# A change to a kernel

A Trainium2 kernel in raw Bass. Each change is traced through the code before it is run; then its result is given, and at the end why.

## The inputs

From the reference program:

~~~python
D_MODEL = 1024
BATCH = 1
SEQ = 512
DEPTH = 1
GRID_W = 64
POOL_WINDOWS = (2, 4, 8, 16)
POOL_WIDTH = D_MODEL // 2
POOL_GROUP = POOL_WIDTH // len(POOL_WINDOWS)
ATTN_HEADS = 8
HEAD_DIM = (D_MODEL // 2) // ATTN_HEADS
ATTN_WIDTH = ATTN_HEADS * HEAD_DIM
MIX_WIDTH = POOL_WIDTH + ATTN_WIDTH
WIN_ROWS_MAX = 8
WIN_COLS = 16
N_EXPERTS = 16
EC_CAPACITY = 2
D_EXPERT = 2 * D_MODEL
PLE_DIM = 256
RMS_EPS = 1e-6
DEPTH_2 = 2
N_A_LAYERS = DEPTH_2 // 2
N_B_LAYERS = DEPTH_2 - N_A_LAYERS
EPS = 1e-6
CHUNK = 128
A_WIDTH = 2 * D_MODEL
A_GROUP_WIDTH = 256
A_GROUPS = A_WIDTH // A_GROUP_WIDTH
HEAD_DIM_2 = 128
DILATED_GROUPS = ((128, 1), (512, 4), (2048, 16))
N_GROUPS = len(DILATED_GROUPS)
Q_HEADS_PER_GROUP = D_MODEL // HEAD_DIM_2
KV_HEADS_PER_GROUP = 2
Q_PER_KV = Q_HEADS_PER_GROUP // KV_HEADS_PER_GROUP
N_Q_HEADS = N_GROUPS * Q_HEADS_PER_GROUP
N_KV_HEADS = N_GROUPS * KV_HEADS_PER_GROUP
B_WIDTH = Q_HEADS_PER_GROUP * HEAD_DIM_2
BAND = 128
def setup_inputs(seed=0):
    out = dict(first_inputs(seed))
    for name, value in second_inputs(seed + 1).items():
        if name != "x":
            out[name + "_2"] = value
    return out
def setup_inputs(seed=0):
    import zlib
    import numpy as np
    out = dict(_drawn_inputs(seed))
    spreads = {}
    factors = {'norm_mix': 4.053,
     'pool_scale': 4.054,
     'q_norm': 8.0,
     'k_norm': 8.0,
     'rpb': 5.334,
     'norm_ffn': 4.328,
     'norm_ple': 8.0,
     'norm_ple_post': 6.953,
     'a_ada_b_2': 8.0,
     'a_norm_g_2': 6.822,
     'a_sgu_g_2': 8.0,
     'a_b_spatial_2': 8.0,
     'kv_ada_b_2': 8.0,
     'kv_norm_g_2': 8.0,
     'k_norm_g_2': 8.0,
     'b_ada_b_2': 8.0,
     'b_norm_g_2': 8.0,
     'b_q_norm_g_2': 8.0}
    for name, (base, spread) in spreads.items():
        noise = np.random.default_rng([zlib.crc32(name.encode()), seed]).standard_normal(out[name].shape)
        drawn = base * np.exp(spread * noise) if base else spread * noise
        out[name] = __import__('jax').numpy.asarray(drawn.astype(out[name].dtype))
    for name, factor in factors.items():
        out[name] = (out[name] * factor).astype(out[name].dtype)
    return out
~~~

## The kernel

This version passes the check below. Parts that the changes do not touch are left out, as marked.

~~~python
from contextlib import ExitStack
import numpy as np
import concourse.bass as bass
from concourse import mybir
P = 128
D = 1024
KD = D // P
S = 512
NT = S // P
HD1, H1 = 64, 8
ROWS, COLS = 8, 64
WIN = 16
NE, CAP, F = 16, 64, 2048
# ... lines 14 to 17 left out
SLAB = 2048
SLAB_E = 2 * SLAB
SLABS_E = 12
RING_E = 9
TURN = 3
ADDS = 8 * NE
# ... lines 24 to 37 left out
def grid_constants():
    i = np.arange(P)
    ident = np.eye(P, dtype=np.float32)
# ... lines 41 to 51 left out
    early = np.concatenate([ident, blocks, jmod, stack], axis=1)
# ... lines 53 to 59 left out
    wins = np.concatenate([window(1, (0, 1, 2)), window(0, (0, 1)), window(3, (2, 3)), ident], axis=1)
# ... lines 61 to 69 left out
def bass_kernel(nc, a, out):
# ... lines 71 to 77 left out
    with ExitStack() as ctx:
# ... lines 79 to 82 left out
        RAW = [at(f"raw{i}", 16 + 8 * i, [P, SLAB]) for i in range(RING)]
        WHI = [at(f"w_hi{i}", 48 + 16 * i, [P, SLAB], F32R) for i in range(2)]
        WLO = [at(f"w_lo{i}", 56 + 16 * i, [P, SLAB], F32R) for i in range(2)]
# ... lines 86 to 89 left out
        E_PLACES = (172, 206.84375, 32, 16, 48, 112, 64, 140, 96)
        WE = [at(f"w_expert{i}", kb, [P, SLAB_E]) for i, kb in enumerate(E_PLACES)]
# ... lines 92 to 109 left out
        XE = at("chosen", 128, [P, KD // 2, P])
        XG = at("gathered_rows", 130, [P, 512])
        HT = at("hidden_t", 188, [P, KD, P])
        GSIL = at("gate_silu", 197, [P, D])
        HR = at("hidden_rows", 197, [P, D])
# ... lines 115 to 123 left out
        PROJ_HI = at("w_proj_hi", 96, [P, SLAB], F32R)
        PROJ_LO = at("w_proj_lo", 104, [P, SLAB], F32R)
        PTOK = at("p_tok", 104, [P, NT, 256])
        WORK = [at(f"topk_work{i}", 132 + 2 * i, [NE, S]) for i in range(2)]
        MASK = at("topk_mask", 136, [NE, S])
        TIES = at("rank_ties", 128, [P, S])
        ABOVE = at("rank_above", 132, [P, SLAB])
        WR = at("w_router_sb", 194.5, [P, KD, P // 4])
        FOLD = at("router_fold", 195.5, [P, NE])
        AFF = at("affinity", 192.5, [P, NT, NE + 1])
        POS = at("position", 193, [P, NT, NE + 1])
# ... lines 135 to 156 left out
        CE = at("const_early", 201, [P, 3 * P + CAP])
# ... lines 158 to 162 left out
        ident, blocks64, jmod = CE[:, 0:P], CE[:, P:2 * P], CE[:, 2 * P:3 * P]
# ... lines 164 to 194 left out
        stream, n_of, before = [], {"W": [], "A": []}, {}
# ... lines 196 to 212 left out
        def tm_slabs(w, k0=0, cols=2, c0=0):
            return [[slab("W", tm_src(w, k0 + 4 * s, c0 + 512 * h)) for s in range(2)] for h in range(cols)]
# ... lines 215 to 262 left out
        def note_norm(k):
# ... lines 264 to 266 left out
            for kc in range(KD):
                if k == 0 and kc == 6:
                    note(("cols",), "dve")
# ... lines 270 to 306 left out
        for h in range(2):
            for t in range(NT):
                note(("wout", h, t), "dve")
                for u in ((), (0,), (1,), (2, 3))[t] if h else ():
                    note(("turn", u, 0), "act")
                    note(("turn", u, 1), "dve")
# ... lines 313 to 405 left out
                note(("q2ss", 0, 0), "act", 2)
            for key in ends_in(u - 1) if u else []:
                if key[0] == "q2":
                    note(("q2ss",) + key[1:], "act", 2)
            if u == 18:
                note(("nm_t",), "dve", 2)
            if u == 19:
                note(("l_t",), "dve", 2)
            if u == 20:
                note(("dilated",), "dve", 2)
            if u:
                note(("t", u - 1), "act", 5)
            for key in ends_in(u):
                note_chunk(key)
            if u:
                note(("o", u - 1), "o", 6 + (u - 1) % 2)
        note_chunk(("z", 4))
        note(("w_t",), "dve", 2)
        note(("w_d",), "dve", 5)
        note_chunk(("z", 5))
        Z_STEPS = (3, 3, 3, 3, 2, 2, 0, 0)
        for h in range(H2):
            note(("comb", h), "dve", 3 + h % 2)
            count["lo"] += 1
            if h == 2:
                note_chunk(("z", 6))
            if h == 5:
                note_chunk(("z", 7))
        ring[0] = 5
        for h in range(2):
            for t in range(NT):
                note(("bo", h, t), "dve")
        def bank(key):
            return PS[fills[key][3]]
        def fill_no(key):
            return fills[key][0] + 1
        PS = [ctx.enter_context(nc.psum_tensor(f"bank{i}", [P, 512], F32)) for i in range(8)]
        def sem(name):
# ... lines 444 to 449 stand in the diff
        f_hi, f_lo = sem("split_hi"), sem("split_lo")
        freed = {"act": sem("bank_read_by_act"), "dve": sem("bank_read_by_dve"), "lo": f_lo,
                 "head": sem("head_scaled"), "o": sem("outputs_copied")}
        ada_fold = sem("ada_folded")
        s_const, s_rows, s_x = sem("consts_loaded"), sem("rows_loaded"), [sem(f"x_loaded{t}") for t in range(NT)]
        s_wins, s_ga, s_wp, s_cnt = sem("windows_loaded"), sem("gate_a_bias"), sem("w_pool_loaded"), sem("counts_loaded")
        s_rpb, s_pad, s_bias = sem("rpb_loaded"), sem("rpb_zeroed"), sem("bias_loaded")
        s_init, s_cols, s_csil, s_cexp = sem("dve_init"), sem("cols_ready"), sem("c_silu"), sem("c_exp")
        n_sq, n_ms, n_sqrt, n_rstd, n_xn, n_xa = (sem(x) for x in ("norm_sq", "norm_ms", "norm_sqrt", "norm_rstd", "norm_x", "norm_x_act"))
        h_sq, h_rec = sem("head_sq"), sem("head_rec")
        p_step = sem("pool_step")
        a_nm, a_exp, a_rr, a_nrm = sem("neg_max"), sem("exp_done"), sem("row_rec"), sem("probabilities")
        s_grow, s_late, s_wr, s_p, s_wz = sem("gain_row"), sem("late_loaded"), sem("router_loaded"), sem("p_loaded"), sem("router_padded")
        r_used, k_step, k_exp = sem("router_step"), sem("topk_step"), sem("router_exp")
        s_xr, s_shift = sem("rows_rooted"), sem("logits_shifted")
        x_upd = sem("x_updated")
        s_store = sem("stored")
        m_x, m_xt, m_s, m_h, m_c = (sem(x) for x in ("e_gathered", "e_chosen_turned", "e_sel_turned", "e_hidden_turned", "e_combined"))
        v_silu, v_xg, v_xe, v_st, v_ht, v_y = (sem(x) for x in ("e_silu", "e_rows", "e_chosen", "e_sel_t", "e_hidden_t", "e_y"))
        d_selg, d_sel, d_cur, d_hid, d_add = (sem(x) for x in ("e_selg", "e_sel", "e_cur", "e_hidden", "e_added"))
        g_small, s_ws, s_bs, s_gb = sem("gmlp_step"), sem("w_spatial_loaded"), [sem("b_spatial0"), sem("b_spatial1")], sem("gate_b_bias")
        c_step, c_exp = sem("merge_step"), sem("merge_exp")
        c_mid, d_own, d_dil = sem("merge_sum"), sem("own_rows_weighed"), sem("dilated_rows_weighed")
        kv_full, b_full = sem("kv_norm_scaled"), sem("b_norm_scaled")
        used_by, halves = {}, [0]
        def tm_used(ws, key):
            halves[0] += 1
            used_by[ws[0]] = (half_used, halves[0])
            used_by[ws[1]] = (filled, fill_no(key))
        for i, w in W_IN.items():
            used_by[w] = (filled, fill_no(("in", 2 * i + 1)))
        tm_used(W_V[0], ("v", 3))
        for h in range(2):
            tm_used(W_OUT[h], ("wout", h, 3))
        used_by[W_PROJ] = (filled, fill_no(("proj", 1, 3)))
        for h in range(2):
            tm_used(W_PGATE[h], ("pgate", h, 3))
        for h in range(4):
# ... lines 488 to 511 left out
        def down_slab(i):
            return 2 * (i % 2) + i // 2
        def e_last(kb):
            last = NE * SLABS_E - 1
            return last - (last - E_PLACES.index(kb)) % RING_E + 1
# ... lines 517 to 531 left out
        n_half, n_half_ms = sem("norm_first_half"), sem("norm_first_half_ms")
# ... lines 533 to 563 left out
        LGX = at("logits_x", 193.5, [P, NT, NE])
# ... lines 565 to 567 left out
        M8 = FSM[0:NE, 32:40]
        RANK_GE, RANK_GT, RANK_EQ, RANK = FSM[:, 40:44], FSM[:, 44:48], FSM[:, 48:52], FSM[:, 52:56]
        k_rank, k_rank_sum = sem("rank_counted"), sem("rank_summed")
        ONEROW = bass.AP(ONES.ap().tensor, ONES.ap().offset, [[ONES.ap().ap[0][0], NE], [0, S]])
        V_NORMED = 7
        e_sq, v_sq, g_act, x_mul, s_ada, g_mul = sem("e_sq"), sem("v_sq"), sem("gmlp_act"), sem("x_mul"), sem("ada_scaled"), sem("gated_values")
# ... lines 574 to 586 left out
        def _(sp):
# ... lines 588 to 603 left out
                sp.dma_start(raw3(n, src.shape[1]), src).then_inc(loaded[slot(n)], 16)
            wg, wu = (a[x][0].rearrange("e (s p k) f -> e s p (k f)", p=P, k=2) for x in ("w_gate", "w_up"))
            wd = a["w_down"][0].rearrange("e (s p k) d -> e s p (k d)", p=P, k=4)
            def load_expert(e, i, place):
                src = (wg, wu)[i // 4][e, i % 4] if i < 8 else wd[e, down_slab(i - 8)]
                sp.dma_start(WE[place][:, :], src).then_inc(e_loaded[place], 16)
            for n in range(1, N_E - 1):
                load(n)
                if n == 4:
                    sp.dma_start(CW[:, :], c_wins).then_inc(s_wins, 16)
                if n == 10:
                    load_expert(0, 1, 1)
            sp.wait_ge(filled, fill_no(("ot1", 3)))
            sp.dma_start(PTOK[:, :, :], a["p"][0, 0].rearrange("(t p) d -> p t d", p=P)).then_inc(s_p, 16)
            sp.dma_start(CL[:, :], c_late).then_inc(s_late, 16)
            sp.dma_start(QGS, c_steep).then_inc(s_late, 16)
            sp.wait_ge(filled, fill_no(("pool", 3)))
            sp.dma_start(GROW[:, :], bc(a["norm_ffn"], 0, D)).then_inc(s_grow, 16)
            sp.wait_ge(s_wz, 1)
            sp.dma_start(WR[:, :, 0:NE], a["w_router"][0].rearrange("(k p) e -> p k e", p=P)).then_inc(s_wr, 16)
            load(N_E - 1)
            for g in range(RING_E):
                if g == 1:
                    continue
                if g == 2:
                    for n in (N_E - 3, N_E - 2):
                        _, kind, i = stream[n]
                        sp.wait_ge(lo_ready, i + 1) if kind == "W" else sp.wait_ge(ada_fold, fold_done(i))
                if g == 3:
                    _, kind, i = stream[N_E - 4]
                    sp.wait_ge(lo_ready, i + 1) if kind == "W" else sp.wait_ge(ada_fold, fold_done(i))
                    sp.wait_ge(lo_ready, W_PROJ + 1)
                if g == 4:
                    sp.wait_ge(*used_by[W_OUT[1][0]])
                if g == 5:
                    sp.wait_ge(filled, fill_no(("wout", 1, 3)))
                if g == 7:
                    sp.wait_ge(filled, fill_no(("logits",)))
# ... lines 642 to 653 stand in the diff
                _, kind, i = stream[n]
                if n < N_E + RING:
                    sp.wait_ge(e_used, e_last(16 + 16 * (slot(n) // 2)))
                if n == N_E + RING:
                    sp.wait_ge(e_used, e_last(140))
                    sp.dma_start(GROW_E[:, :], bc(a["norm_ple_post"], 0, D)).then_inc(s_grow, 16)
                if kind == "W" and i == W_AV[0][0]:
                    sp.wait_ge(d_add, ADDS)
                    sp.dma_start(WS_IN[:, :, :], a["a_w_spatial_2"][0].rearrange("g t s -> t g s")).then_inc(s_ws, 16)
                    sp.dma_start(GATE_A[:, :], bc(a["a_ada_b_2"], 2 * D, D)).then_inc(s_ga, 16)
                    sp.dma_start(GATE_B[:, :], bc(a["b_ada_b_2"], 2 * D, D)).then_inc(s_gb, 16)
                if kind == "W" and i in W_AU:
                    g = W_AU.index(i)
                    if g >= 2:
                        sp.wait_ge(freed["dve"], fills[("am", g - 2, 1)][2])
                    sp.dma_start(BS[g % 2][:, :], bc(a["a_b_spatial_2"], g * P, P)).then_inc(s_bs[g % 2], 16)
                load(n)
            rows_out = out[0].rearrange("(t p) d -> p t d", p=P)
            sp.wait_ge(x_upd, 28)
            sp.dma_start(rows_out[:, :, 0:512], X[:, :, 0:512]).then_inc(s_store, 16)
            for t in range(NT):
                sp.wait_ge(x_upd, 29 + t)
                sp.dma_start(rows_out[:, t, 512:D], X[:, t, 512:D]).then_inc(s_store, 16)
            sp.wait_ge(s_store, 16 * (NT + 1))
        @block.gpsimd
        def _(pool):
            nc.gpsimd.memset(RPB[:, :, :], 0.0).then_inc(s_pad, 1)
            pool.wait_ge(s_pad, 1)
            pool.dma_start(RPB[:, :, WIN:WIN + 31], a["rpb"][0]).then_inc(s_rpb, 16)
            pool.wait_ge(s_rpb, 16)
            for r in range(ROWS):
                pool.dma_start(bass.AP(rpb_wide.tensor, r * H1 * ROWS * 63, [[ROWS * 63, H1], [1, ROWS * 63]]),
                               RPB[:, r:r + ROWS, :].rearrange("h k j -> h (k j)")).then_inc(s_rpb, 16)
            pool.dma_start(rpb_wide[ROWS * H1 * ROWS * 63:].rearrange("(a b) -> a b", a=1), RPB[0:1, 0, 0:16]).then_inc(s_rpb, 16)
            pool.wait_ge(s_rpb, 16 * (ROWS + 2))
            pool.wait_ge(filled, fill_no(("in", 4)))
            for half in range(2):
                pool.dma_start(BIAS[half * 64:(half + 1) * 64, :, :].rearrange("p k j -> p (k j)"),
# ... lines 692 to 735 left out
        def _(pe):
# ... lines 737 to 748 left out
            def keep_busy(key, n):
                before_ = fills[key][4]
                pe.wait_ge(freed[fills[before_][1]], fills[before_][2])
                for _ in range(n):
                    nc.tensor.transpose(bank(key)[:, 0:P], ident, ident)
            def norm_by_tiles(k):
                banks = {}
                def turn(chunks, t):
                    pe.wait_ge(*rows_scaled(k, t, chunks[0] // 4))
                    for kc in chunks:
                        if t == 0:
                            banks[kc] = begin(("norm", k, kc))
                        last = nc.tensor.transpose(banks[kc][:, t * P:(t + 1) * P], XNORM[k][:, t, kc * P:(kc + 1) * P], ident)
                        if t == NT - 1:
                            last.then_inc(filled, 1)
                for t in range(NT - 1):
                    for chunks in (range(0, 4), range(4, KD)):
                        turn(chunks, t)
                    if t:
                        keep_warm(banks[0], NT - 1, 10 if t == 1 else 4)
                for chunks in (range(0, 4), range(4, KD)):
                    turn(chunks, NT - 1)
            def keep_warm(b, t, n):
                for _ in range(n):
                    nc.tensor.transpose(b[:, t * P:(t + 1) * P], ident, ident)
            def norm(k):
                banks = []
                for chunks in (range(0, 4), range(4, KD)) if k in (3, 4) else (range(0, 6), range(6, KD)):
                    for t in range(NT):
                        pe.wait_ge(*rows_scaled(min(k, 4), t, chunks[0] // 4))
                        for kc in chunks:
                            if t == 0:
                                banks.append(begin(("norm", k, kc)))
                            last = nc.tensor.transpose(grid_tile(banks[kc], t) if k == 0 else banks[kc][:, t * P:(t + 1) * P],
                                                       XNORM[k][:, t, kc * P:(kc + 1) * P], ident)
                            if t == NT - 1:
                                last.then_inc(filled, 1)
                    if k == 0 and chunks[0] == 0:
                        pe.wait_ge(s_rows, 16 * (len(COL_ROWS) + 2))
                        b = begin(("cols",))
                        nc.tensor.transpose(b[:, 0:NCOL], ROWS_IN[0:NCOL, :], ident[0:NCOL, 0:NCOL]).then_inc(filled, 1)
# ... lines 790 to 792 left out
            def fm_chunk(w, c, key, ah, al, f0=None):
                hi, lo = slab_ready(w)
                b = begin(key)
                for kc in range(KD):
                    if f0 is not None:
                        pe.wait_ge(f_lo, f0 + kc + 1)
                    cols = slice(kc * 256 + c * P, kc * 256 + (c + 1) * P)
                    mm(b[:, :], hi[:, cols], ah[:, kc, :], start=(kc == 0), stop=False)
                    mm(b[:, :], hi[:, cols], al[:, kc, :], start=False, stop=False)
                    last = mm(b[:, :], lo[:, cols], ah[:, kc, :], start=False, stop=(kc == KD - 1))
                last.then_inc(filled, 1)
            def tm_unit(ws, keys, ah, al, f0=None, halves=(0, 1), between=None, ahead=None, by_chunks=False):
                banks = []
                for s in range(2):
# ... lines 807 to 821 left out
                    for t in range(NT):
# ... lines 823 to 827 left out
                        for k in range(4):
# ... lines 829 to 833 left out
                            first, final = s == 0 and k == 0, s == 1 and k == 3
                            mm(b[:, :], a_hi, hi[:, r], start=first, stop=False)
# ... lines 836 to 872 left out
            def first_chunks():
                w = W_IN[HEADS1[0] // 2]
                banks = {}
                def products(c, kc, weights, x, start=False, stop=False):
                    cols = slice(kc * 256 + c * P, kc * 256 + (c + 1) * P)
                    return mm(banks[c][:, :], weights[:, cols], x[:, kc, :], start=start, stop=stop)
# ... lines 879 to 904 left out
            def in_step(s):
# ... lines 906 to 908 left out
                cols = slice(kc * 256 + j % 2 * P, kc * 256 + (j % 2 + 1) * P)
                mm(b[:, :], hi[:, cols], AH[:, kc, :], start=(kc == 0), stop=False)
                mm(b[:, :], hi[:, cols], AL[:, kc, :], start=False, stop=False)
                last = mm(b[:, :], lo[:, cols], AH[:, kc, :], start=False, stop=(kc == KD - 1))
# ... lines 913 to 917 left out
            for i in range(N1 + 1):
# ... lines 919 to 933 left out
                for x in range(2):
                    if i:
# ... lines 936 to 938 left out
                        for k in range(len(kts)):
                            last = nc.tensor.transpose(b[:, k * P:(k + 1) * P], SP1[2 * ((i - 1) % 2) + x][:, k * P:(k + 1) * P],
                                                       ident)
# ... lines 942 to 963 left out
            def turn_rows(t):
                pe.wait_ge(*rows_scaled(1, t))
                for x in range(2):
                    b = begin(("turn", t, x))
                    for k in range(4):
                        last = nc.tensor.transpose(b[:, k * P:(k + 1) * P], XNORM[1][:, t, (4 * x + k) * P:(4 * x + k + 1) * P],
                                                   ident)
# ... lines 971 to 974 left out
            for h in range(2):
# ... lines 976 to 978 left out
                if h == 0:
                    pe.wait_ge(s_p, 16)
                    for c in range(2):
                        b = begin(("pt", c))
                        for t in range(NT):
                            last = nc.tensor.transpose(b[:, t * P:(t + 1) * P], PTOK[:, t, c * P:(c + 1) * P], ident)
# ... lines 985 to 987 left out
            for t in range(NT):
# ... lines 989 to 992 left out
                pe.wait_ge(freed["act"], fills[("turn", t, 0)][2])
                pe.wait_ge(freed["dve"], fills[("turn", t, 1)][2])
# ... lines 995 to 1002 left out
            def projected(h, t):
                b = begin(("proj", h, t))
                for k in range(2):
                    r = slice(k * D + h * 512, k * D + (h + 1) * 512)
                    p_h, p_l = PH[:, k, t * P:(t + 1) * P], PL[:, k, t * P:(t + 1) * P]
                    mm(b[:, :], p_h, hi[:, r], start=(k == 0), stop=False)
                    mm(b[:, :], p_h, lo[:, r], start=False, stop=False)
                    last = mm(b[:, :], p_l, hi[:, r], start=False, stop=(k == 1))
                last.then_inc(filled, 1)
            projected(0, 0)
            b = begin(("logits_t",))
            for t in range(NT):
                if t == 0:
                    pe.wait_ge(freed["act"], fills[("logits",)][2])
                last = mm(b[:, t * NE:(t + 1) * NE], LGT[:, t * P:(t + 1) * P], FOLD[:, :], start=True, stop=True)
            last.then_inc(filled, 1)
            projected(0, 1)
            pe.wait_ge(k_step, 5)
            b = begin(("aff_b",))
            for t in range(NT):
                last = nc.tensor.transpose(b[:, t * P:(t + 1) * P], column_of(AFF, t, 0, P), ident)
            last.then_inc(filled, 1)
            b = begin(("aff_t",))
            for t in range(NT):
                last = nc.tensor.transpose(b[0:NE, t * P:(t + 1) * P], AFF[:, t, 0:NE], ident)
            last.then_inc(filled, 1)
            for i in range(2, 2 * NT):
                projected(i // NT, i % NT)
            def turn_ranks():
                b = begin(("pos_t",))
                for i, (rows, n) in enumerate(((MASK, 1), (WORK[1], 2))):
                    pe.wait_ge(k_step, 5 + 16 + n)
                    for t in range(NT):
                        last = nc.tensor.transpose(b[:, (i * NT + t) * NE:(i * NT + t + 1) * NE], rows[:, t * P:(t + 1) * P],
                                                   ident[0:NE, 0:NE])
                last.then_inc(filled, 1)
            def gather():
                for t in range(NT):
                    for x in range(2):
# ... lines 1042 to 1049 stand in the diff
            def turn_selection():
                for t in range(NT):
                    last = nc.tensor.transpose(PS[7][:, t * P:(t + 1) * P], SELG[:, t, :], ident)
                last.then_inc(m_s, 1)
            def turn_hidden(half):
                for j in range(4):
                    cols = HR[:, half * 512:(half + 1) * 512].rearrange("p (c k) -> p k c", k=4)[:, j, :]
                    last = nc.tensor.transpose(PS[half][:, j * P:(j + 1) * P], cols, ident)
                last.then_inc(m_h, 1)
            def expert_in(place, k, b0):
                for n in range(2):
                    for x in range(2):
                        c0 = k % 2 * F + x * D + n * 512
                        last = mm(PS[b0 + n][HALF[x], :], XE[:, k % 4, HALF[k // 4]], WE[place][:, c0:c0 + 512],
# ... lines 1064 to 1069 stand in the diff
                    for x in range(2):
                        c0 = k * D + x * 512
                        last = mm(PS[4][HALF[x], :], HT[:, 4 * q + k, HALF[half]], WE[place][:, c0:c0 + 512],
                                  start=(i == 0 and k == 0), stop=(i == 7 and k == 3), skip_group_check=True)
                if i % 2:
                    last.then_inc(e_used, 1)
            def combine(t, base_):
                if t:
                    pe.wait_ge(d_add, base_ + 2 * t)
                for x in range(2):
                    mm(PS[6 + x][:, :], SELT[HALF[x], t * P:(t + 1) * P], Y[HALF[x], :], start=True, stop=True
                       ).then_inc(m_c, 1)
            pe.wait_ge(freed["act"], fills[("proj", 1, 0)][2])
            pe.wait_ge(d_sel, 1)
# ... lines 1084 to 1101 stand in the diff
                        expert_out(g % RING_E, n - 16)
                    if n == 0 and not first:
                        pe.wait_ge(v_y, e)
                        pe.wait_ge(v_st, e)
                    if 1 <= n <= 4 and not first:
                        combine(n - 1, e * 8 - 8)
                    if n == 5 and first:
                        turn_ranks()
                    if n == 9:
                        if first:
                            pe.wait_ge(freed["dve"], COUNT_BEFORE_E["dve"])
                        else:
                            pe.wait_ge(d_add, e * 8)
                        pe.wait_ge(d_selg, e + 1)
                        turn_selection()
                    if n == 15:
                        pe.wait_ge(d_sel, e + 2)
                        gather()
                        for half in range(2):
# ... lines 1121 to 1127 stand in the diff
                for i_e in range(1, TURN + 1):
# ... lines 1129 to 1135 stand in the diff
                       ).then_inc(m_c, 1)
            def x_turned(chunks):
                for t in range(NT):
                    pe.wait_ge(d_add, ADDS - 8 + max(4, 2 * t + 2))
                    for kc in chunks:
                        b = begin(("norm", 2, kc)) if t == 0 else bank(("norm", 2, kc))
                        last = nc.tensor.transpose(b[:, t * P:(t + 1) * P], X[:, t, kc * P:(kc + 1) * P], ident)
                        if t == NT - 1:
                            last.then_inc(filled, 1)
            def first_gates():
                banks = []
                for s in range(2):
                    w = W_PGATE[0][s]
                    hi, lo = w_hi(w), w_lo(w)
                    pe.wait_ge(hi_ready, w + 1)
                    for n, (x, weights) in enumerate(((AH, hi), (AH, lo), (AL, hi))):
                        if n == 1:
                            pe.wait_ge(lo_ready, w + 1)
                        for kc in range(4 * s, 4 * s + 4):
                            if n != 1:
                                pe.wait_ge(f_lo if n else f_hi, 18 + kc + 1)
                            for t in range(NT):
                                key = ("pgate", 0, t)
                                if s == 0 and n == 0 and kc == 0:
                                    banks.append(begin(key, ends_next=False))
                                last = mm(banks[t][:, :], x[:, kc, t * P:(t + 1) * P], weights[:, kc % 4 * 512:(kc % 4 + 1) * 512],
                                          start=(s == 0 and n == 0 and kc == 0), stop=(n == 2 and kc == KD - 1))
                                if n == 2 and kc == KD - 1:
                                    ends(key)
                                    last.then_inc(filled, 1)
                        if s == 0 and n == 0:
                            x_turned(range(4, KD))
                    if s == 0:
                        last.then_inc(half_used, 1)
            x_turned(range(0, 4))
            for h in range(2):
                if h == 0:
                    first_gates()
                else:
                    tm_unit(W_PGATE[h], [("pgate", h, t) for t in range(NT)], AH, AL)
                if h == 0:
                    pe.wait_ge(s_ws, 16)
                    for i in range(2):
                        b = begin(("ws", i))
                        for g in range(4):
                            last = nc.tensor.transpose(b[:, g * P:(g + 1) * P], WS_IN[:, 4 * i + g, :], ident)
# ... lines 1182 to 1212 left out
            def first_keys():
                hi, lo = slab_ready(W_K[0])
                banks = {}
                for n in range(KD + 2):
                    if n < KD:
                        pe.wait_ge(f_lo, 50 + n + 1)
                    for c, kc in ((0, n), (1, n - 2)):
# ... lines 1220 to 1223 left out
                        cols = slice(kc * 256 + c * P, kc * 256 + (c + 1) * P)
                        mm(banks[c][:, :], hi[:, cols], BH[:, kc, :], start=(kc == 0), stop=False)
                        mm(banks[c][:, :], hi[:, cols], BL[:, kc, :], start=False, stop=False)
                        last = mm(banks[c][:, :], lo[:, cols], BH[:, kc, :], start=False, stop=(kc == KD - 1))
# ... lines 1228 to 1257 left out
            for t in range(NT):
                b = begin(("v0", t))
                for c in range(KV2):
                    last = nc.tensor.transpose(b[:, c * P:(c + 1) * P], VF[:, c, t * P:(t + 1) * P], ident)
# ... lines 1262 to 1273 left out
            def chunk_step(key, kc):
# ... lines 1275 to 1277 left out
                cols = slice(kc * 256 + j % 2 * P, kc * 256 + (j % 2 + 1) * P)
                mm(b[:, :], hi[:, cols], AH[:, kc, :], start=(kc == 0), stop=False)
                mm(b[:, :], hi[:, cols], AL[:, kc, :], start=False, stop=False)
                last = mm(b[:, :], lo[:, cols], AH[:, kc, :], start=False, stop=(kc == KD - 1))
# ... lines 1282 to 1284 left out
            def rows_turned(key, src):
                b = begin(key)
                for t in range(NT):
                    last = nc.tensor.transpose(b[0:H2, t * P:(t + 1) * P], src[:, t * H2:(t + 1) * H2], ident)
                last.then_inc(filled, 1)
            def rows_back(key, srcs):
                b = begin(key)
                for i, src in enumerate(srcs):
                    for t in range(NT):
                        last = nc.tensor.transpose(b[:, (i * NT + t) * H2:(i * NT + t + 1) * H2], src[:, t * P:(t + 1) * P],
                                                   ident[0:H2, 0:H2])
                last.then_inc(filled, 1)
            pe.wait_ge(freed["act"], fills[("v0", 3)][2])
            for u in range(NU + 1):
                if u < NU:
                    d, t, h, keys, n = pair2(u)
                    b = begin(("s", u))
                    for x in range(2):
                        pe.wait_ge(freed["head"], fills[("q2", 2 * d, h + x)][2])
                        for k, (kg, kt) in enumerate(keys if d else keys[:1]):
                            cols = P if d else n
                            last = mm(b[:, x * 256 + k * P:x * 256 + k * P + cols], QB[kg][:, h + x, t * P:(t + 1) * P],
                                      K2[:, kg, h // 4, kt * P:kt * P + cols], start=True, stop=True)
# ... lines 1308 to 1320 left out
                if u:
# ... lines 1322 to 1324 left out
                    for x in range(2):
                        for k in range(len(keys)):
                            last = nc.tensor.transpose(b[:, x * 256 + k * P:x * 256 + (k + 1) * P],
                                                       SP2[2 * ((u - 1) % 2) + x][:, k * P:(k + 1) * P], ident)
# ... lines 1329 to 1350 left out
            def merged(h):
# ... lines 1352 to 1354 left out
                for d in range(2):
                    for t in range(NT):
                        last = mm(tile_of(b[:, :], d, t), O2[d][:, h, t, :], ident, is_transpose=True,
# ... lines 1358 to 1370 left out
        def _(act):
# ... lines 1372 to 1375 left out
            def split_upto(w_last):
                while split_at[0] <= w_last:
# ... lines 1378 to 1382 left out
                    nc.scalar.copy(w_hi(w)[:, :], RAW[slot(n)][:, :]).then_inc(hi_ready, 1)
# ... lines 1384 to 1426 left out
            def norm_hi(k, chunks=range(KD)):
                for kc in chunks:
# ... lines 1429 to 1445 left out
            def attention1():
                for i in range(N1 + 1):
                    j = ended_in(i - 1)
                    if j is not None and j < 4:
                        nc.scalar.copy(UP[:, j, 8:8 + S].rearrange("p (r c) -> p c r", r=ROWS),
# ... lines 1451 to 1459 left out
                    if i:
                        n = item1(i - 1)[4]
                        for x in range(2):
                            b = take(("a1t", i - 1, x))
                            nc.scalar.copy(PT1[x][:, 0:n], b[:, 0:n]).then_inc(freed["act"], 1)
# ... lines 1465 to 1492 left out
            for t in range(NT):
                nc.scalar.copy(V1[:, t, :], take(("v", t))[:, :]).then_inc(freed["act"], 1)
# ... lines 1495 to 1501 left out
            split_upto(W_OUT[0][1] + 1)
            for c in range(2):
                split_hi(("pt", c), PH[:, c, :])
            split_upto(W_OUT[1][1] + 1)
            def turned_rows(t):
                if t == 0:
                    act.wait_ge(f_lo, f[0])
                if t >= 2:
                    act.wait_ge(r_used, t - 1)
                nc.scalar.copy(XT4[t % 2 * 2], take(("turn", t, 0))[:, :]).then_inc(freed["act"], 1)
            for t in range(NT):
                act.wait_ge(freed["dve"], fills[("wout", 1, t)][2])
                if t:
                    act.wait_ge(n_sq, 4 + t)
                square_row(1, t, JUNK_MIX[:, :])
                if t:
                    turned_rows(t - 1)
            turned_rows(NT - 1)
            roots(1)
            nc.scalar.copy(LGT, take(("logits",))[:, :]).then_inc(freed["act"], 1)
            tables(ACT.Exp)
            act.wait_ge(s_shift, 1)
            nc.scalar.activation(LGX[:, :, :], LGX[:, :, :], ACT.Exp).then_inc(k_exp, 1)
            act.wait_ge(n_rstd, small_step(1, 0))
            for t in range(NT):
                act.wait_ge(filled, fill_no(("turn", t, 1)))
                nc.scalar.activation(XNORM[1][:, t, :], XNORM[1][:, t, :], ACT.Identity, scale=RSTD[:, t:t + 1]).then_inc(s_xr, 1)
            for h in range(2):
                for t in range(NT):
                    nc.scalar.copy(E_[:, t, h * 512:(h + 1) * 512], take(("proj", h, t))[:, :]).then_inc(freed["act"], 1)
            def square_ple(t):
                act.wait_ge(freed["act"], fills[("proj", 1, t)][2])
                if t:
                    act.wait_ge(e_sq, t)
                nc.scalar.activation(JUNK[:, :], E_[:, t, :], ACT.Square, accum_out=ESS[:, t:t + 1]).then_inc(e_sq, 1)
            def rows_in(n):
                act.wait_ge(m_x, n)
                nc.scalar.copy(XG[:, :], PS[5][:, :]).then_inc(v_xg, 1)
            def chosen_out(n):
# ... lines 1541 to 1548 stand in the diff
            act.wait_ge(e_sq, NT)
            with act.Fori(0, NE) as e:
                act.wait_ge(e_used, e * SLABS_E + 4)
                for h in range(2):
                    nc.scalar.activation(GSIL[:, h * 512:(h + 1) * 512], PS[h][:, :], ACT.Silu).then_inc(v_silu, 1)
                act.wait_ge(m_s, e + 1)
                nc.scalar.copy(SELT[:, :], PS[7][:, :]).then_inc(v_st, 1)
                rows_in(e + 2)
                for h in range(2):
# ... lines 1558 to 1564 stand in the diff
            split_upto(W_PGATE[0][0])
            norm_hi(2, range(0, 4))
            split_upto(W_PGATE[0][1])
            norm_hi(2, range(4, KD))
            act.wait_ge(d_add, ADDS)
            for t in range(NT):
                square_row(2, t, XNORM[2][:, t, :])
            roots(2)
            act.wait_ge(k_step, 25)
            nc.scalar.activation(ERSTD, ESS, ACT.Sqrt).then_inc(k_exp, 1)
            tables(ACT.Sigmoid)
            for h in range(2):
                split_upto(W_PGATE[h][1] + 1)
                for t in range(NT):
                    i = 4 * h + t
                    b = take(("pgate", h, t))
                    if i >= 2:
                        act.wait_ge(x_upd, i - 1)
                    if i == 0:
                        act.wait_ge(n_rstd, small_step(2, 0))
                    nc.scalar.activation(SQ[i % 2][:, :], b[:, :], ACT.Sigmoid, scale=RSTD[:, t:t + 1]).then_inc(freed["act"], 1)
                    if h == 1:
                        act.wait_ge(x_upd, t + 1)
                        square_half(3, t, 0, SSH).then_inc(n_half, 1)
                    if h == 1 and t:
                        act.wait_ge(x_upd, 4 + t)
                        square_half(3, t - 1, 1, SS).then_inc(n_sq, 1)
            tables(ACT.Sqrt)
            act.wait_ge(x_upd, 8)
            square_half(3, NT - 1, 1, SS).then_inc(n_sq, 1)
            roots(3)
            act.wait_ge(n_rstd, small_step(3, 0))
            for x in range(2):
                for t in (1, 3):
                    nc.scalar.activation(XNORM[3][:, t, half(x)], X[:, t, half(x)], ACT.Identity, scale=RSTD[:, t:t + 1]
                                         ).then_inc(n_xa, 1)
            norm_full(3)
            split_upto(W_AV[0][1])
            tables(ACT.Gelu_apprx_tanh)
# ... lines 1604 to 1637 left out
            for kc in range(KD):
                b = take(("norm", 4, kc))
                scaled(b[:, :], NORM_MUL[4](kc), NORM_ADD[4](kc), kv_full)
                nc.scalar.copy(XT[:, kc, :], b[:, :]).then_inc(freed["act"], 1)
# ... lines 1642 to 1648 left out
            for c in range(KV2):
                nc.scalar.copy(VF[:, c, :], take(("vf", c))[:, :]).then_inc(freed["act"], 1)
# ... lines 1651 to 1657 left out
            for t in range(NT):
                nc.scalar.copy(V2[:, 1:3, t, :], take(("v12", t))[:, :].rearrange("p (g d) -> p g d", g=2)
# ... lines 1660 to 1662 left out
            for t in range(NT):
                nc.scalar.copy(V2[:, 0, t, :], take(("v0", t))[:, 0:256]).then_inc(freed["act"], 1)
# ... lines 1665 to 1677 left out
            for u in range(NU + 1):
# ... lines 1679 to 1687 left out
                if u:
# ... lines 1689 to 1694 left out
                    nc.scalar.copy(PT2[(u - 1) % 2][:, :].rearrange("p (x n) -> p x n", x=2)[:, :, 0:n],
# ... lines 1696 to 1724 left out
            for h in range(H2):
# ... lines 1726 to 1732 left out
                nc.scalar.copy(BH[:, h, :], FULL[h % 2][:, :]).then_inc(f_hi, 1)
# ... lines 1734 to 1736 left out
        def _(dve):
# ... lines 1738 to 1885 left out
            nc.vector.tensor_copy(PCOL[:, 0:NCOL], take(("cols",))[:, 0:NCOL]).then_inc(freed["dve"], 1)
# ... lines 1887 to 1948 left out
            nc.vector.tensor_reduce(FOLD[:, :], ident.rearrange("p (j e) -> p e j", j=4)[:, 0:NE, :], AX.X, ALU.add
# ... lines 1950 to 1952 left out
            def turned_rows(t):
                if t >= 2:
                    dve.wait_ge(r_used, t - 1)
                nc.vector.tensor_copy(XT4[t % 2 * 2 + 1], take(("turn", t, 1))[:, :]).then_inc(freed["dve"], 1)
# ... lines 1957 to 1979 left out
            lg = b[:, 0:NT * NE].rearrange("p (t e) -> p t e", e=NE)
            dve.wait_ge(n_rstd, small_step(1, 0))
            tt(LGX[:, :, :], lg, spread(RSTD, NE), ALU.mult).then_inc(freed["dve"], 1)
# ... lines 1983 to 1985 left out
            tt(LGX[:, :, :], LGX[:, :, :], spread(RMX, NE), ALU.subtract).then_inc(s_shift, 1)
# ... lines 1987 to 1991 left out
            tt(AFF[:, :, 0:NE], LGX[:, :, :], spread(RRC, NE), ALU.mult).then_inc(k_step, 1)
# ... lines 1993 to 2019 left out
            for r in range(CAP // 8):
                left = WORK[r % 2][:, :] if r else take(("aff_t",))[0:NE, :]
# ... lines 2022 to 2033 left out
            nc.vector.tensor_copy(POS[:, :, 0:NE], b[:, 0:NT * NE].rearrange("p (t e) -> p t e", e=NE)).then_inc(k_step, 1)
            dve.wait_ge(k_step, n + 3)
            tt(POS[:, :, 0:NE], b[:, NT * NE:2 * NT * NE].rearrange("p (t e) -> p t e", e=NE), POS[:, :, 0:NE], ALU.mult
# ... lines 2037 to 2043 left out
            def hidden(e):
                dve.wait_ge(e_used, e * SLABS_E + 8)
                for h in range(2):
                    dve.wait_ge(v_silu, e * 2 + (h + 1))
                    r = slice(h * 512, (h + 1) * 512)
                    tt(HR[:, r], GSIL[:, r], PS[2 + h][:, :], ALU.mult).then_inc(d_hid, 1)
# ... lines 2050 to 2052 left out
            dve.wait_ge(m_x, 1)
            select_inputs(lambda t: POS[:, t, 1:2])
            hidden(0)
            with dve.Fori(1, NE) as e:
# ... lines 2057 to 2066 left out
                dve.wait_ge(m_x, e + 1)
                select_inputs(lambda t: POSN[:, t:t + 1])
                for j in range(8):
                    add_combined(j, e * 8 - 8, PS[6 + j % 2])
                hidden(e)
            for j in range(8):
                add_combined(j, 8 * NE - 8, PS[j])
# ... lines 2074 to 2267 left out
~~~

## The check

Each version is built for the chip and then run in the instruction-level simulator with its race detector on. The run must end, and the outputs must be finite and agree with the reference within bounds. A version can fail by a data race, a semaphore race, a deadlock, NaN or inf, wrong values, a read of memory that it has not written, or a refusal by the build. The simulator fills memory that was never written with NaN and refuses most reads of bytes that still belong to an earlier tile.

## Change 1, to the kernel above

~~~diff
--- before.py
+++ after.py
@@ -444,6 +444,7 @@
             return ctx.enter_context(nc.semaphore(name))
         loaded = [sem(f"slab_loaded{i}") for i in range(RING)]
         hi_ready, lo_ready = sem("w_hi_ready"), sem("w_lo_ready")
+        e_half = sem("expert_half_slab_used")
         half_used, e_used = sem("first_slab_used"), sem("expert_slab_used")
         e_loaded = [sem(f"expert_loaded{i}") for i in range(RING_E)]
         filled = sem("bank_filled")
@@ -642,12 +643,16 @@
                 if g == 8:
                     sp.wait_ge(filled, fill_no(("proj", 1, 3)))
                 load_expert(0, g, g)
+            for x in range(2):
+                sp.wait_ge(e_half if x == 0 else e_used, 1)
+                sp.dma_start(WE[0][:, x * SLAB:(x + 1) * SLAB], wd[0, down_slab(RING_E - 8)][:, x * SLAB:(x + 1) * SLAB]
+                             ).then_inc(e_loaded[0], 16)
             with sp.Fori(0, NE // TURN) as turn:
-                for q in range(TURN * SLABS_E):
+                for q in range(1, TURN * SLABS_E + 1):
                     sp.wait_ge(e_used, turn * (TURN * SLABS_E) + (q + 1))
                     r = q + RING_E
                     load_expert(turn * TURN + r // SLABS_E, r % SLABS_E, r % RING_E)
-            for g in range(RING_E + NE // TURN * TURN * SLABS_E, NE * SLABS_E):
+            for g in range(1 + RING_E + NE // TURN * TURN * SLABS_E, NE * SLABS_E):
                 sp.wait_ge(e_used, g - RING_E + 1)
                 load_expert(g // SLABS_E, g % SLABS_E, g % RING_E)
             for n in range(N_E, len(stream)):
@@ -1042,8 +1047,8 @@
                         last = mm(PS[5][HALF[x], :], SEL[:, t, :], XNORM[1][:, t, x * 512:(x + 1) * 512],
                                   start=(t == 0), stop=(t == NT - 1), skip_group_check=True)
                 last.then_inc(m_x, 1)
-            def turn_chosen():
-                for c in range(KD // 2):
+            def turn_chosen(chunks=range(KD // 2)):
+                for c in chunks:
                     cols = XG[:, c // 2 * 256:(c // 2 + 1) * 256].rearrange("p (j k) -> p k j", k=2)[:, c % 2, :]
                     last = nc.tensor.transpose(PS[6][:, c * P:(c + 1) * P], cols, ident)
                 last.then_inc(m_xt, 1)
@@ -1064,6 +1069,7 @@
                                   start=(k == 0), stop=(k == KD - 1), skip_group_check=True)
                 if k % 2:
                     last.then_inc(e_used, 1)
+                return last
             def expert_out(place, i):
                 q, half = i // 4, i // 2 % 2
                 for k in (2 * (i % 2), 2 * (i % 2) + 1):
@@ -1084,18 +1090,24 @@
             pe.wait_ge(s_xr, NT)
             gather()
             pe.wait_ge(freed["dve"], fills[("aff_b",)][2])
-            pe.wait_ge(v_xg, 1)
-            turn_chosen()
+            for x in range(2):
+                pe.wait_ge(v_xg, x + 1)
+                turn_chosen((2 * x, 2 * x + 1))
             pe.wait_ge(freed["act"], COUNT_BEFORE_E["act"])
             def expert(e, turn, i_e, first=False):
                 for n in range(2 * SLABS_E):
                     g = i_e * SLABS_E + n // 2
                     if n == 0:
-                        pe.wait_ge(v_xe, e + 1)
+                        pe.wait_ge(v_xe, 1 if first else e + 2)
+                    if n == 2 and first:
+                        pe.wait_ge(v_xe, 2)
                     if n % 2 == 0:
-                        pe.wait_ge(e_loaded[g % RING_E], turn * (16 * TURN * SLABS_E // RING_E) + 16 * (g // RING_E + 1))
+                        by_halves = 16 if g % RING_E == 0 and g else 0
+                        pe.wait_ge(e_loaded[g % RING_E], turn * (16 * TURN * SLABS_E // RING_E) + (16 * (g // RING_E + 1) + by_halves))
                     if n < 16:
-                        expert_in(g % RING_E, n % 8, 2 * (n // 8))
+                        last = expert_in(g % RING_E, n % 8, 2 * (n // 8))
+                        if n == 0 and first:
+                            last.then_inc(e_half, 1)
                     else:
                         if n in (16, 20):
                             pe.wait_ge(v_ht, e * 2 + (1 + (n == 20)))
@@ -1121,7 +1133,7 @@
                             pe.wait_ge(d_hid, e * 2 + (half + 1))
                             turn_hidden(half)
                     if n == 18:
-                        pe.wait_ge(v_xg, e + 2)
+                        pe.wait_ge(v_xg, e + 3)
                         turn_chosen()
             expert(0, 0, 0, first=True)
             with pe.Fori(0, NE // TURN) as turn:
@@ -1129,7 +1141,7 @@
                     expert(turn * TURN + i_e, turn, i_e)
             pe.wait_ge(v_st, NE)
             pe.wait_ge(v_y, NE)
-            pe.wait_ge(v_xe, NE + 1)
+            pe.wait_ge(v_xe, NE + 2)
             for t in range(NT):
                 for x in range(2):
                     mm(PS[2 * t + x][:, :], SELT[HALF[x], t * P:(t + 1) * P], Y[HALF[x], :], start=True, stop=True
@@ -1541,8 +1553,13 @@
                 act.wait_ge(m_xt, n)
                 nc.scalar.copy(XE[:, :, :], PS[6][:, :].rearrange("p (c j) -> p c j", c=KD // 2)).then_inc(v_xe, 1)
             square_ple(0)
-            rows_in(1)
-            chosen_out(1)
+            act.wait_ge(m_x, 1)
+            for x in range(2):
+                nc.scalar.copy(XG[:, x * 256:(x + 1) * 256], PS[5][:, x * 256:(x + 1) * 256]).then_inc(v_xg, 1)
+            for x in range(2):
+                act.wait_ge(m_xt, x + 1)
+                nc.scalar.copy(XE[:, 2 * x:2 * x + 2, :], PS[6][:, x * 256:(x + 1) * 256].rearrange("p (c j) -> p c j", c=2)
+                               ).then_inc(v_xe, 1)
             for t in range(1, NT):
                 square_ple(t)
             tables(ACT.Silu)
@@ -1558,7 +1575,7 @@
                     act.wait_ge(m_h, e * 2 + (h + 1))
                     nc.scalar.copy(HT[:, 4 * h:4 * h + 4, :], PS[h][:, :].rearrange("p (c j) -> p c j", c=4)
                                    ).then_inc(v_ht, 1)
-                chosen_out(e + 2)
+                chosen_out(e + 3)
                 act.wait_ge(e_used, e * SLABS_E + SLABS_E)
                 nc.scalar.copy(Y[:, :], PS[4][:, :]).then_inc(v_y, 1)
             tables(ACT.Sqrt)
~~~

### Trace

1. The hunks in order.
 - New semaphore `e_half`.
 - SP: slab 9 (expert 0, i=9, place 0) goes as two half DMAs into `WE[0]`, gated by `e_half` and `e_used`. The loop shifts to q=1..36 and the tail starts at 190.
 - PE: `turn_chosen` takes `chunks`, and `expert_in` returns `last`.
 - PE before the experts: two turns of two chunks each, XG to PS[6], on `v_xg` 1 and 2.
 - PE in `expert`: new `v_xe` values, a second wait at n=2, `by_halves` on `e_loaded[0]`, and `e_half` at n=0.
 - PE later: `v_xg` e+3 at n=18, and `v_xe` NE+2 at the end.
 - ACT: the first XG copy from PS[5] and the first XE copy from PS[6] are halved. In the loop, `chosen_out(e + 3)`.

2. `e_half`: does its increment cover every read of the first half? At n=0, k=0, so `c0 = k % 2 * F + x * D + n * 512` gives 0, 512, 1024 and 1536, which is columns 0..2047. `last` is the final matmul of those four, and the Trainium skill's TensorE page says MATMULs complete in program order. k=0 does not take the `if k % 2` branch, so `last` gets only one increment. `SLAB` is 2048, so the x=0 DMA overwrites exactly columns already read. The x=1 DMA waits for `e_used` 1, which is set after k=1 has read 2048..4095. Ordered.

3. Source of the halves: `down_slab(9 - 8)` = 2*1+0 = 2, the same index `load_expert(0, 9, 0)` would use. A wd row is k*d = 4*1024 = 4096 elements, and the two slices 0:2048 and 2048:4096 cover it.

4. Which slabs does SP load? Old q=0 (r=9) is now outside the loop.
 - Turn 0: q=1 waits for `e_used` 2 and loads r=10 into place 1. q=36 waits for 37 and loads r=45, which is expert 3, i=9, place 0.
 - Turn 1: q=1 waits for 38 and loads global 46.
 - Turn 4: q=36 loads global 189. The tail range(190, 192) loads 190 and 191.
 No slab is skipped or doubled. Each wait is for slab r-9 to be used: r=45 needs 37 uses, meaning slab 36 done.

5. `e_loaded[0]` values: slab 0 gives 16, slab 9 gives 48, slab 18 gives 64.
 - PE at g=9 in the first expert: 16*2+16 = 48.
 - g=18, turn 0: 16*3+16 = 64.
 - g=45, turn 4: 256+16*6+16 = 368. Global 189 is index 21, 16*22+16 = 368.
 Can the two half DMAs in flight on one semaphore satisfy a wait early? The only wait while they fly is for 48, which needs both full increments. The wait for 16 was passed before `e_half` was set. The DMA of slab 18 waits for `e_used` 10, after 48 was seen. No ambiguity. Other places have `by_halves` = 0 and keep their counts.

6. Chosen-row counters after the prologue: `v_xg`=2, `m_xt`=2, `v_xe`=2, `m_x`=1.
 - e=0: `rows_in(2)` makes `v_xg` 3, and PE at n=18 waits for e+3 = 3. The turn makes `m_xt` 3, `chosen_out(3)` waits for 3, and `v_xe` becomes 3.
 - e=1, n=0 waits for e+2 = 3.
 - e=8: PE waits for `v_xe` 10, made by iteration 7 (2+8).
 - e=15: `v_xg` 18, `m_xt` 18, `v_xe` 18, and the end waits for NE+2 = 18.
 These agree, with no deadlock in this cycle.

7. First expert's XE reads: n=0 and n=1 use `XE[:, k % 4, ...]` chunks 0 and 1, covered by `v_xe` 1. n=2 needs chunk 2, covered by `v_xe` 2. ACT may write chunks 2 and 3 while PE reads 0 and 1: disjoint SBUF bytes. PE then writes banks 0 and 1 while ACT may read bank 6, so different banks.

8. XG halves: chunks 0 and 1 read columns 0..255, chunks 2 and 3 read 256..511. `v_xg` 1 and 2 cover them. PS[5] is next written by the gather at n=15. PE has by then passed `v_xe` 1, and ACT issues both XG copies before its first XE copy; the `m_xt` 2 chain behind `v_xe` 2 also requires `v_xg` 2. Closed.

9. PS[6] in the prologue: are the PE writes of the second turn ordered with ACT's first read of that bank?
 - PE: waits `v_xg` 1, transposes c=0,1 into columns 0..255, `m_xt` 1. It then waits `v_xg` 2 and transposes c=2,3 into columns 256..511, `m_xt` 2.
 - ACT: copies XG half 0 (`v_xg` 1), half 1 (`v_xg` 2), then `act.wait_ge(m_xt, 1)` and reads `PS[6][:, 0:256]`.
 PE's second pair needs only `v_xg` 2, which fires before ACT's read is issued. ACT's read needs only `m_xt` 1, which fires before the second pair. Neither waits for the other.

10. Do the disjoint columns save it? `PS[6]` is one bank of 512 fp32. Both accesses cover all 128 partitions, hence the same four quadrants. The Trainium skill's PSUM page says that a TensorE write and a ScalarE read in one bank and quadrant collide even at disjoint columns, raising an error and corrupting readers, and that PSUM must be guarded by bank × quadrant. Before the change one `m_xt` followed all four transposes, so ACT read a quiet bank.

11. Is overlap likely in time? Once ACT finishes XG half 1, PE is free to start c=2 as soon as c=1 is done, and ACT is free to start its read at the same moment. The two start almost together. The `v_xe` and COUNT_BEFORE_E waits on PE come after the second turn, so they do not separate them.

12. Weighing: slab counts, half-slab reuse and the shifted counters all close. The open pair is ACT's read of `PS[6][:, 0:256]` against PE's transposes into `PS[6][:, 256:512]`, met once before expert 0 with no semaphore edge on any schedule. The forecast is a reported PSUM bank conflict there, ahead of any output comparison. The remaining doubt is whether the detector marks this particular pair by bank.

Verdict before the run: it fails with a data race (chance of passing: 12 in 100).

### Result

The version failed with a data race.

~~~text
PsumBankConflict: PSUM bank conflict (core 0): Activation READ(bank6) and the earlier PE WRITE(bank6) both use PSUM bank 6, partitions 0-31, and nothing orders them: the earlier instruction is PE instruction #1005 and engine Activation is only synchronized with PE instructions through #1003.
Prior Instruction I-2134 :  PE Matmult out=[dt.float32@bank6_set+384:[[512, 128], [1, 128]]] in=[dt.float32@const_early_153_set:[[448, 128], [1, 128]], dt.float32@gathered_rows_98_set+257:[[512, 128], [2, 128]]] start_tensor_calc=True stop_tensor_calc=True is_transpose=True tile_size=(128, 128) tile_position=(0, 0)  update:S[e_chosen_turned]++1
Current Instruction I-7650 : ACT TensorCopy wait:S[e_chosen_turned]>=1 out=[dt.float32@chosen_97_set:[[512, 128], [1, 256]]] in=[dt.float32@bank6_set:[[512, 128], [1, 256]]]  update:S[e_chosen]++1
~~~

## Trying a fix

Step 9 found it: PE #1005 is the c=3 transpose at `bank6_set+384`, and Activation is synchronized only through #1003, c=1. The second pair needs another bank. `PS[5]` suits: `v_xg` 2 already proves it read out, and both halves stay overlapped.

~~~diff
--- before.py
+++ after.py
@@ -1048,8 +1048,8 @@
                                   start=(t == 0), stop=(t == NT - 1), skip_group_check=True)
                 last.then_inc(m_x, 1)
-            def turn_chosen(chunks=range(KD // 2)):
+            def turn_chosen(chunks=range(KD // 2), b=PS[6]):
                 for c in chunks:
                     cols = XG[:, c // 2 * 256:(c // 2 + 1) * 256].rearrange("p (j k) -> p k j", k=2)[:, c % 2, :]
-                    last = nc.tensor.transpose(PS[6][:, c * P:(c + 1) * P], cols, ident)
+                    last = nc.tensor.transpose(b[:, c * P:(c + 1) * P], cols, ident)
                 last.then_inc(m_xt, 1)
             def turn_selection():
@@ -1093,5 +1093,5 @@
             for x in range(2):
                 pe.wait_ge(v_xg, x + 1)
-                turn_chosen((2 * x, 2 * x + 1))
+                turn_chosen((2 * x, 2 * x + 1), PS[6 - x])
             pe.wait_ge(freed["act"], COUNT_BEFORE_E["act"])
             def expert(e, turn, i_e, first=False):
@@ -1559,5 +1559,5 @@
             for x in range(2):
                 act.wait_ge(m_xt, x + 1)
-                nc.scalar.copy(XE[:, 2 * x:2 * x + 2, :], PS[6][:, x * 256:(x + 1) * 256].rearrange("p (c j) -> p c j", c=2)
+                nc.scalar.copy(XE[:, 2 * x:2 * x + 2, :], PS[6 - x][:, x * 256:(x + 1) * 256].rearrange("p (c j) -> p c j", c=2)
                                ).then_inc(v_xe, 1)
             for t in range(1, NT):
~~~

PE writes bank 5 only after both XG copies have read it, while ACT reads bank 6; ACT reads bank 5 only after `m_xt` 2. The next gather into `PS[5]` comes at n=15, behind the `v_xe` 2 wait at n=2. No count changes. The remaining risk is a left-out line that counts `v_xe`, `v_xg` or `m_xt`, or a fault hidden behind this early one; neither seems likely. Chance of passing: 87 in 100.

The patched version passed the check.

The run confirms the cure by the check; the patched version was not run on a chip. It gives up nothing of the change, and the looped turns still use bank 6 with one `m_xt` count. "The second pair needs another bank" is too strong: a wait for `v_xe` 1 before that pair would also order it, at the cost of the overlap. The run did not test the half-slab hunks alone.

## Why change 1 failed

The deciding rule is the message's, and the Trainium skill's PSUM page agrees. It reports that a TensorE write and a ScalarE read overlapping in one bank and quadrant raise `PSUM_COLLISION`, with mostly wrong data for the reader. By that page, a chip would meet the error where the two overlap in time; this version was not run on one. Before the change, all four chunks were turned ahead of a single `m_xt`, and ACT read after it.

The trace in hindsight. Steps 9 and 10 decided it. The slab waits, 48, 64 and 368 on `e_loaded[0]`, and the final 18 recount correctly.

Step 9 overreaches twice. For "which fires before ACT's read is issued", the code has no wait on `v_xg` before that read, so issue may precede the increment. For "which fires before the second pair", PE does not wait on `m_xt`, so chunk 2 may start before the increment. The missing edge stands without either.

Step 11's "start almost together" is a timing guess, not run. The result settles step 12's doubt whether the detector marks this pair by bank.

To carry over. When one PSUM hand-over between two engines is split into parts with a semaphore count each, check that the write of the next part is ordered with the read of the previous one, or lies in another bank or in another quadrant of 32 partitions; disjoint columns of one bank and quadrant do not separate them.
